# A change to a kernel

A Trainium2 kernel in raw Bass. Each change is traced through the code before it is run; then its result is given, and at the end why.

## The inputs

From the reference program:

~~~python
D_MODEL = 1024
BATCH = 1
SEQ = 128
DEPTH = 1
DEC_BATCH = 1
DEC_SEQ = 256
PAST_LEN = 128
GRID_W = 64
EPS = 1e-6
N_MOD = 6
A_HEADS = 8
A_HEAD_DIM = 64
A_V_DIM = 2 * A_HEAD_DIM
A_QK_W = A_HEADS * 2 * A_HEAD_DIM
A_V_W = A_HEADS * A_V_DIM
Q_BLOCK = 128
ROPE_BASE = 10000.0
S_INNER = 2 * D_MODEL
S_HEADDIM = 64
S_HEADS = S_INNER // S_HEADDIM
S_GROUPS = 4
S_HPG = S_HEADS // S_GROUPS
S_STATE = 128
S_CONV = 3
S_CHUNK = 128
S_CONV_CH = S_INNER + 2 * S_GROUPS * S_STATE
N_EXPERTS = 16
EC_FACTOR = 2
D_FF = 2 * D_MODEL
IN_SIZES = (A_QK_W, A_QK_W, A_V_W, S_INNER, S_CONV_CH, 2 * S_HEADS, 2 * D_MODEL)
IN_SPLIT = tuple(sum(IN_SIZES[:i + 1]) for i in range(len(IN_SIZES) - 1))
IN_WIDTH = sum(IN_SIZES)
kernel_name = 'hybrid_diffattn_ssd_ec_diffusion_step'
~~~

The reference program's inputs, by name, type and shape:

~~~text
x_prompt: float32 [1, 128, 1024]
x_sample: float32 [1, 256, 1024]
cache_k: float32 [1, 1, 128, 8, 128]
cache_v: float32 [1, 1, 128, 8, 128]
state_ssd: float32 [1, 1, 2, 32, 64, 128]
c: float32 [1, 1024]
c_ctx: float32 [1024]
w_ada: float32 [1, 1024, 6144]
b_ada: float32 [1, 6144]
g_pre_mix: float32 [1, 1024]
g_post_mix: float32 [1, 1024]
g_pre_ffn: float32 [1, 1024]
g_post_ffn: float32 [1, 1024]
w_in: float32 [1, 1024, 10304]
lam_q1: float32 [1, 64]
lam_k1: float32 [1, 64]
lam_q2: float32 [1, 64]
lam_k2: float32 [1, 64]
w_subln: float32 [1, 128]
conv_w: float32 [1, 3, 3072]
conv_b: float32 [1, 3072]
dt_bias: float32 [1, 2, 32]
a_log: float32 [1, 2, 32]
d_skip: float32 [1, 32]
w_ssd_norm: float32 [1, 2048]
w_o_attn: float32 [1, 1024, 1024]
w_o_ssd: float32 [1, 2048, 1024]
w_out: float32 [1, 1024, 1024]
w_router: float32 [1, 1024, 16]
w_gate: float32 [1, 16, 1024, 2048]
w_up: float32 [1, 16, 1024, 2048]
w_down: float32 [1, 16, 2048, 1024]
~~~

## The kernel

This version passes the check below. Parts that the changes do not touch are left out, as marked.

~~~python
import math
from contextlib import ExitStack
import numpy as np
import concourse.bass as bass
from concourse import mybir
F32 = mybir.dt.float32
U32 = mybir.dt.uint32
ALU = mybir.AluOpType
ACT = mybir.ActivationFunctionType
AX = mybir.AxisListType
P = 128
NT = 3
NTOK = NT * P
D = 1024
KT = D // P
EPS = 1e-6
CW = 512
A_HEADS, A_HD, A_VD = 8, 64, 128
S_INNER, S_HEADS, S_HD, S_GROUPS, S_STATE = 2048, 32, 64, 4, 128
S_HPG = S_HEADS // S_GROUPS
NE, CAP_P, CAP_S, D_FF = 16, 16, 32, 2048
CAP = CAP_P + CAP_S
HALF = P // 2
GE = 4
# ... lines 25 to 30 left out
FF_SLOTS = 6
# ... lines 32 to 53 left out
EC = 12
def by_partition(block):
    return block.reshape(KT, P, -1).transpose(1, 0, 2).reshape(P, -1)
def lay_out_small(inputs):
    def col(name):
        return np.asarray(inputs[name], np.float32).reshape(-1, P).T
    def row(name):
        return np.tile(np.asarray(inputs[name], np.float32).reshape(1, -1), (P, 1))
# ... lines 62 to 69 left out
    ck = np.asarray(inputs["cache_k"])[0, 0].transpose(2, 1, 0)[HEAD_ORDER]
    return {n: np.ascontiguousarray(a) for n, a in
            (("vectors", vectors), ("lam", lam), ("x_cm", x_cm), ("h0_cm", h0), ("ck_cm", ck))}
def lay_out_weights(inputs):
    mixer = np.empty((len(MIXER_CHUNKS), P, KT * CW), np.float32)
    for n, (_, name, c, k, _) in enumerate(MIXER_CHUNKS):
        block = np.asarray(inputs[name])[0, k * D:(k + 1) * D, c:c + CW]
        if name == "w_in" and c < V0:
# ... lines 78 to 91 stand in the diff
    c = np.zeros((P, C_END), np.float32)
    i = np.arange(P)
    c[:, C_ID:C_ID + P] = np.eye(P)
    c[:, C_TF:C_TF + P] = i[:, None] <= i[None, :]
    c[:, C_TB:C_TB + P] = i[:, None] >= i[None, :]
    half, nf = A_HD // 2, A_HD // 4
    c[:, C_ON:C_ON + P] = 1.0
    tok = np.arange(2 * P)
# ... lines 100 to 111 left out
        self.eng, self.sem, self.n = eng, sem, 0
# ... lines 113 to 117 left out
def build(nc, t_in, t_out, consts, scratch):
    ctx = ExitStack()
    with ctx:
        arena = ctx.enter_context(nc.sbuf_tensor("arena", [P, 53184], F32))
        psum = ctx.enter_context(nc.psum_tensor("psum", [P, 8, 512], F32))
        sems = {}
        def sem(name):
            if name not in sems:
                sems[name] = ctx.enter_context(nc.semaphore(name))
            return sems[name]
        def at(kib, *shape):
            n = int(np.prod(shape))
            off = int(kib * 256)
            assert off + n <= 53184, (kib, shape)
            v = arena[:, off:off + n]
            if len(shape) == 1:
                return v
            names = "abcd"[:len(shape)]
# ... lines 136 to 142 stand in the diff
        cos_t, sin_t = cst[:, C_COS:C_COS + 2 * P], cst[:, C_SIN:C_SIN + 2 * P]
        iota = cst[:, C_IO:C_IO + 2]
        sm = [101.0]
        def small(*shape):
            v = at(sm[0], *shape)
            sm[0] += int(np.prod(shape)) / 256
# ... lines 149 to 163 left out
        stat = small(48)
        neg_max, row_max, row_sum, inv_sum = small(2, 2), small(2, 2), small(2, 2), small(2, 2)
        route = small(8)
# ... lines 167 to 208 left out
        hT = at(122, 16, HALF)
        xe = at(126, KT, HALF)
# ... lines 211 to 218 left out
        early_6, early_7a, early_7b = at(178, KT, CW), at(194, 6, CW), at(130, 2, CW)
        early_8a, early_8b = at(170, 4, CW), at(146, 4, CW)
        y = at(134, NT, D)
        SG_p, SG_s = at(134, NE, CAP_S), at(136, 2, NE * CAP_S)
        S_s, S_p = at(140, 2, (NE - GE) * CAP_S), at(143, (NE - GE) * CAP_P)
        S0_s, S0_p = at(144, 2, GE * CAP_S), at(145, GE * CAP_P)
        idx0_s, idx0_p = at(145.25, GE * CAP_S), at(145.75, GE * CAP_P)
        idx_s, idx_p = at(154, NE * CAP_S), at(128, NE * CAP_P)
        x2T = at(146, KT, NTOK)
        xe0 = at(162, KT, GE, HALF)
        stage_s, stage_p = at(146, D), at(150, D)
        sq_out = at(166, D)
# ... lines 231 to 237 stand in the diff
        diag = at(203.75, 2, 4, P)
        yg = at(178, NT, D)
        mod_rows = at(89.25, 2, CW)
        weight_slot = {0: slots[0], 1: slots[1], 2: slots[2], 3: slots[3], "a": slots[4], "b": at(134, KT, CW)}
        last_sq = at(32, 2, NT, CW)
        mixer_w, expert_w, dt_cols = t_in["mixer_chunks"], t_in["expert_chunks"], t_in["dt_columns"]
        NM = len(MIXER_CHUNKS)
        chunk_no = {c[0]: n for n, c in enumerate(MIXER_CHUNKS)}
# ... lines 246 to 250 left out
        def beside(g, t):
            if g + 1 < S_GROUPS:
                return [[("x", g + 1, 0), ("x", g + 1, 1)], [("x", g + 1, 2), ("x", g + 1, 3), ("z", g + 1, 0)],
                        [("z", g + 1, 1), ("z", g + 1, 2)]][t]
            return [[("g", i) for i in range(3)], [("g", i) for i in range(3, 6)], [("g", 6), ("g", 7)]][t]
# ... lines 256 to 264 left out
        def modulations(i):
            return [work[i][1] for work in (middle, ending) if i in work and work[i][0] == "ada"]
# ... lines 267 to 281 stand in the diff
            n_p, n_x, n_f, n_t = [0], [0], [0], [0]
            x_ring = [4, 4, 0]
            AT["chunk_end"] = {}
            def p_written():
                pe.wait_ge(sem("p_free"), n_p[0])
            def x_written():
                pe.wait_ge(sem("x_free"), n_x[0])
# ... lines 289 to 296 left out
            def x_bank():
                n = n_x[0]
                n_x[0] += 1
                first, size, since = x_ring
# ... lines 301 to 315 left out
            def cm_tile(key, ct, src=None):
                src = h1T if src is None else src
# ... lines 318 to 334 left out
            def ada(n, b):
                w = chunk("ada", n)
                for k in range(KT):
                    q = k % 4
                    mm = pe.matmul(b[32 * q:32 * q + 32, :], cond[:, k, :], w[:, k, :], start=k < 4, stop=k >= 4,
                                   tile_position=(0, 32 * q))
# ... lines 341 to 354 left out
            def transposes(blocks):
                b = x_bank()
                at_ = 0
                for src in blocks:
                    rows, width = src.shape[0], int(np.prod(src.shape[1:]))
# ... lines 360 to 557 left out
            def scores(i):
                h, t = pairs[i]
                k0, kn = (0, P) if t == 0 else (P, NTOK)
# ... lines 561 to 726 left out
            def piece(kind, n):
                number = piece_no[kind, n]
                if number:
                    pe.wait_ge(sem("piece_free"), number)
                b = psum[:, 7]
                if kind == "index":
                    pe.wait_ge(sem("idx_ready"), 3 if n == "s" else 4)
                    src_ = idx_s if n == "s" else idx_p
                    mm = pe.matmul(b[:, 0:src_.shape[1]], ones[0:NE, :], src_[0:NE, :], start=True, stop=True)
                elif kind == "turn" and n < 2:
                    for q in range(4):
                        j, t = 2 * n + q // 2, q % 2
                        mm = pe.transpose(b[:, q * P:(q + 1) * P], SG_s[:, t, j * P:(j + 1) * P], ident)
                elif kind == "turn":
                    for j in range(NE // GE):
                        mm = pe.transpose(b[:, j * P:(j + 1) * P],
                                          SG_p[:, GE * j:GE * (j + 1), :].rearrange("p e c -> p (e c)"), ident)
                elif kind == "xe_s":
                    for t in (1, 2):
                        mm = pe.matmul(b[:, 0:(NE - GE) * CAP_S], x[:, t, n * P:(n + 1) * P], S_s[:, t - 1, :],
                                       start=t == 1, stop=t == 2)
                elif kind == "xe_p":
                    m_ = (NE - GE) * CAP_P
                    for q in range(2):
                        k = 2 * n + q
                        mm = pe.matmul(b[:, q * m_:(q + 1) * m_], x[:, 0, k * P:(k + 1) * P], S_p, start=True, stop=True)
                else:
# ... lines 754 to 848 stand in the diff
            sp.dma_start(x_cm.rearrange("p k n -> p (k n)"), t_in["x_cm"]).then_inc(sem("x_in"), 16)
            def used(*key):
                name, value = AT["chunk_end"][chunk_no[key]]
                sp.wait_ge(sem(name), value)
            for n in range(NM):
                slot, m = chunk_slot[n], last_in_slot[n]
                if slot in (2, 3) and m is None:
                    sp.wait_ge(sem("ssd_over"), 1)
                if m is not None:
# ... lines 858 to 903 stand in the diff
                sp.dma_start(dst, x[:, t, :]).then_inc(sem("x_stored"), 16)
            sp.wait_ge(sem("x_stored"), 16 * NT)
        n_store = [0]
        @block.gpsimd
        def _(pool):
            pool.dma_start(lam_in.rearrange("p a d -> p (a d)"), t_in["lam"]).then_inc(sem("lam_in"), 16)
            pool.dma_start(dt_w.rearrange("p k n -> p (k n)"), dt_cols).then_inc(sem("dtw_in"), 16)
            pool.memset(stat[:, 40:43], -0.5).then_inc(sem("pool_const"), 1)
            pool.wait_ge(sem("pool_const"), 1)
            def power(out, src, waits):
                pool.wait_ge(sem(waits[0]), waits[1])
                pool.tensor_tensor(out, src, stat[:, 40:41], ALU.pow).then_inc(sem("pow_done"), 1)
            def store(dst, src, waits):
                pool.wait_ge(sem(waits[0]), waits[1])
                n_store[0] += 1
                pool.dma_start(dst, src).then_inc(sem("stored"), 16)
            pool.wait_ge(sem("ms_ready"), 1)
            pool.tensor_tensor(stat[:, 0:3], stat[:, 4:7], stat[:, 40:43], ALU.pow).then_inc(sem("rstd_ready"), 1)
# ... lines 922 to 931 left out
            def load_h0(g):
                for d in range(2):
                    pool.dma_start(h0T[:, g % 2, d, :], t_in["h0_cm"][d, g]).then_inc(sem(f"h0_in_d{d}_{g % 2}"), 16)
# ... lines 935 to 980 left out
            pool.memset(xe0[:, :, :, CAP:HALF], 0.0).then_inc(sem("pads_zero"), 1)
            pool.memset(xe[:, :, CAP:HALF], 0.0).then_inc(sem("pads_zero"), 1)
            pool.memset(SG_p[:, :, CAP_P:CAP_S], 0.0).then_inc(sem("pads_zero"), 1)
# ... lines 984 to 987 left out
        def _(act):
# ... lines 989 to 1003 left out
            act.activation(cond_t[:, 0:16], vec_a[:, 80:96], ACT.Tanh, scale=0.5).then_inc(sem("cond_t"), 1)
            act.wait_ge(sem("x_in"), 16)
# ... lines 1006 to 1078 left out
            def distances(u):
                g, t = units[u]
                for d in range(2):
                    n = 2 * u + d
                    act.wait_ge(sem(f"cs_in{n % 4}"), 16 * (n // 4 + 1))
                    for h in range(S_HPG):
                        e_ = ebuf[:, n % 4, h, :]
                        last = act.activation(e_, e_, ACT.Identity, scale=-1.0,
                                              bias=cs[:, t, 32 * d + 8 * g + h:32 * d + 8 * g + h + 1])
                    last.then_inc(sem("d_ready"), 1)
            def decays(u):
                g, t = units[u]
                act.wait_ge(sem("far_ready"), u + 1)
                e_ = ebuf[:, 2 * (u % 2)].rearrange("p h l -> p (h l)")
                act.activation(e_, e_, ACT.Exp, scale=-1.0).then_inc(sem("e_ready"), 1)
                act.wait_ge(sem("x_free"), AT["cb"][u])
                for h in range(S_HPG):
                    last = act.activation(ebuf[:, 2 * (u % 2) + 1, h, :], cbm[:, u % 2, 0, :], ACT.Copy,
                                          scale=dt[:, t, 8 * g + h:8 * g + h + 1])
# ... lines 1098 to 1119 left out
            def filled(kind, n):
# ... lines 1121 to 1123 left out
                if kind in ("q", "k"):
# ... lines 1125 to 1129 left out
                    act.activation(rope_raw[:, i % 2, :], b[:, P:NTOK], ACT.Copy).then_inc(sem("f_free"), 1)
# ... lines 1131 to 1184 left out
            def l_exp(t):
                act.wait_ge(sem("lgm_ready"), TILES.index(t) + 1)
                act.activation(lg[:, t, :], lg[:, t, :], ACT.Exp, accum_out=l_sum[:, t:t + 1]).then_inc(sem("lge_ready"), 1)
# ... lines 1188 to 1199 left out
            def to_experts(half, cnd, o, cap):
                b = p_take()
                n_ = GE * cap
# ... lines 1203 to 1209 left out
            to_experts(0, 1, 0, CAP_S)
            to_experts(1, 1, 0, CAP_S)
            to_experts(1, 0, CAP_S, CAP_P)
            def diagonals(n):
                if n >= 2:
                    act.wait_ge(sem("piece_ready"), piece_no["gate", n - 2] + 1)
                cnd, j = n // 2, n % 2
# ... lines 1217 to 1255 stand in the diff
            n_x, n_t, n_c = [0], [0], [0]
            x_ring = [4, 4, 0]
            z_at = {}
            def x_take():
# ... lines 1260 to 1262 left out
                first, size, since = x_ring
# ... lines 1264 to 1288 left out
            for t in range(NT):
                dve.tensor_scalar(rdiag[:, t, :], ident, stat[:, t:t + 1], None, ALU.mult).then_inc(sem("rdiag_ready"), 1)
# ... lines 1291 to 1309 left out
            for half in range(2):
                ada_cm(2 * half)
                ada_cm(2 * half + 1)
                affine(aff1, 8, 0, 48, 4 * half, 4).then_inc(sem("aff1_ready"), 1)
                dve.wait_ge(sem("aff1_ready"), half + 1)
# ... lines 1315 to 1423 left out
            def farther(u):
                dve.wait_ge(sem("d_ready"), 2 * u + 2)
                e_ = ebuf[:, 2 * (u % 2)]
# ... lines 1427 to 1584 left out
            def diagonals(n):
                for q in range(4):
                    dve.tensor_scalar(diag[:, n % 2, q, :], ident, gpost[:, 4 * (n % 2) + q, n // 2:n // 2 + 1],
                                      None, ALU.mult).then_inc(sem("diag_ready"), 1)
# ... lines 1589 to 1610 left out
            def gated(t, j):
# ... lines 1612 to 1614 left out
                cols_ = slice(j * CW, (j + 1) * CW)
# ... lines 1616 to 1622 left out
            def x_new(t):
# ... lines 1624 to 1626 left out
                for j in range(2):
                    cols_ = slice(j * CW, (j + 1) * CW)
# ... lines 1629 to 1654 left out
            def columns(dst, experts, o, cap):
                iv = idx_f[0:NE, o:o + cap].unsqueeze(1).broadcast_to([NE, experts, cap])
                dve.tensor_tensor(dst[0:NE, :].rearrange("p (e c) -> p e c", c=cap), iv,
                                  wide(ident[0:NE, 0:experts], cap), ALU.mult).then_inc(sem("idx_ready"), 1)
# ... lines 1659 to 1716 left out
            dve.memset(lam_t[:, 5:6], 0.0).then_inc(sem("h_done"), 1)
            dve.memset(lam_t[:, 6:7], 0.0).then_inc(sem("h_done"), 1)
            x_settle()
            dve.memset(lam_t[:, 7:8], 0.0).then_inc(sem("hT_done"), 1)
# ... lines 1721 to 1723 left out
            def piece(kind, n):
                number = piece_no[kind, n]
                dve.wait_ge(sem("piece_ready"), number + 1)
# ... lines 1727 to 1747 left out
                elif kind == "xe_p":
                    m_ = (NE - GE) * CAP_P
                    for q in range(2):
                        k = 2 * n + q
                        last = dve.tensor_scalar(xeT[:, k, :, CAP_S:CAP], b[:, q * m_:(q + 1) * m_].rearrange("p (e c) -> p e c", c=CAP_P),
                                                 aff2[:, k, 0:1], aff2[:, KT + k, 0:1], ALU.mult, ALU.add)
# ... lines 1754 to 1810 stand in the diff
            done = 6 * (NE // GE - 1) + 3
# ... lines 1812 to 1827 stand in the diff
                dve.wait_ge(sem("last_sq_ready"), NT + n + 1)
                dve.tensor_scalar(stat[:, 24 + t:25 + t], y_sq(t, 0), EPS, y_sq(t, 1), ALU.add, ALU.add)\
                   .then_inc(sem("ms4_ready"), 1)
            c.settle()
            for t in TILES:
# ... lines 1833 to 1837 left out
def kernel(**inputs):
# ... lines 1839 to 1849 left out
    for name, a in given.items():
        arrays["in_" + name] = a
        t_in[name] = nc.dram_tensor("in_" + name, a.shape, f32, kind="ExternalInput").ap()
# ... lines 1853 to 1865 left out
~~~

## The check

Each version is built for the chip and then run in the instruction-level simulator with its race detector on. The run must end, and the outputs must be finite and agree with the reference within bounds. A version can fail by a data race, a semaphore race, a deadlock, NaN or inf, wrong values, a read of memory that it has not written, or a refusal by the build. The simulator fills memory that was never written with NaN and refuses most reads of bytes that still belong to an earlier tile.

## Change 1, to the kernel above

~~~diff
--- before.py
+++ after.py
@@ -78,14 +78,19 @@
             block = block.reshape(D, CW // P, P)[:, :, HEAD_ORDER].reshape(D, CW)
         mixer[n] = by_partition(block)
     gate, up, down = (np.asarray(inputs[n])[0] for n in ("w_gate", "w_up", "w_down"))
-    expert = np.empty((NE, EC, P, KT * CW), np.float32)
+    expert = np.empty((NE, EC // 2, P, 2, KT * CW), np.float32)
     for e in range(NE):
         for c in range(EC):
-            if c < 8:
-                block = (gate, up)[c % 2][e][:, (c // 2) * CW:(c // 2 + 1) * CW]
+            u, q = divmod(c, 2)
+            if c < 8 and not e:
+                block = (gate, up)[q][e][:, u * CW:(u + 1) * CW]
+            elif c < 8:
+                block = (gate, up)[u % 2][e][:, u // 2 * D + q * CW:u // 2 * D + (q + 1) * CW]
+            elif e in (0, NE - 1):
+                block = down[e][q * D:(q + 1) * D, (u - 4) * CW:(u - 3) * CW]
             else:
-                block = down[e][(c % 2) * D:(c % 2 + 1) * D, ((c - 8) // 2) * CW:((c - 8) // 2 + 1) * CW]
-            expert[e, c] = by_partition(block)
+                block = down[e][(u - 4) * D:(u - 3) * D, q * CW:(q + 1) * CW]
+            expert[e, u, :, q] = by_partition(block)
     dt = by_partition(np.asarray(inputs["w_in"])[0][:, DT0:DT0 + 64])
     return {"mixer_chunks": mixer, "expert_chunks": expert, "dt_columns": np.ascontiguousarray(dt)}
 def shape_constants():
@@ -136,7 +141,7 @@
             return v.rearrange(f"p ({' '.join(names)}) -> p {' '.join(names)}",
                                **{k: s for k, s in zip(names[1:], shape[1:])})
         slots = [at(16 * s, KT, CW) for s in range(FF_SLOTS)]
-        ff_slots = [slots[n] for n in (2, 1, 0, 3, 4, 5)]
+        slot_pairs = [at(32 * s, 2, KT * CW) for s in range(FF_SLOTS // 2)]
         cst = at(96, C_END)
         ident, tri_f, tri_b = cst[:, C_ID:C_ID + P], cst[:, C_TF:C_TF + P], cst[:, C_TB:C_TB + P]
         ones = cst[:, C_ON:C_ON + P]
@@ -231,7 +236,7 @@
         ysq_out = at(162, 2, CW)
         h_sb = at(156, 2, 2 * P)
         sg = at(158, 2, 2 * P)
-        Gs_cur, Gp_cur = at(160, 2 * P), at(161, P)
+        h_wide, sg_wide = at(156, CW), at(158, CW)
         Gb = at(170, 2, D)
         xeT = at(178, KT, NE - GE, CAP)
         Gt_p, Gt_s = at(196, 4, P), at(198, 4, 2 * P)
@@ -267,15 +272,23 @@
         TILES = (1, 2, 0)
         pieces = [("index", "s"), ("index", "p"), ("turn", 0), ("turn", 1), ("turn", 2)]
         pieces += [("xe_s", k) for k in range(KT)] + [("xe_p", n) for n in range(KT // 2)]
-        beside_experts = {(0, n // 6, n % 6): p for n, p in enumerate(pieces, 4)}
+        beside_experts = {(n // 6, n % 6): p for n, p in enumerate(pieces, 4)}
         n_dispatch = len(beside_experts)
-        beside_experts.update({(NE // GE - 1, 1 + n // 2, 1 + 3 * (n % 2)): ("gate", n) for n in range(4)})
+        beside_experts.update({(NE - 3 + n // 2, 1 + 3 * (n % 2)): ("gate", n) for n in range(4)})
         piece_no = {p: n for n, (_, p) in enumerate(sorted(beside_experts.items()))}
         def y_sq(t, half):
             n = {0: 44, 1: 28, 2: 30}[t] + half
             return stat[:, n:n + 1]
-        def of_group(g, r, per, add):
-            return per * g + add if r is None else r * per + (per + add)
+        FIRST_PAIR = 11
+        def place(n):
+            if n == 15:
+                return "ff_early6", 2, early_6
+            s_, count = ((n - 9) % FF_SLOTS, 2) if n < 15 else ((n - 16) % FF_SLOTS, 3)
+            return f"ff_slot{s_}", count, slots[s_]
+        def pair_place(m):
+            return (m - FIRST_PAIR) % (FF_SLOTS // 2), (m - FIRST_PAIR) // (FF_SLOTS // 2) + 1
+        def combine_banks(g):
+            return (0, 2, 7), (1, 3, 4) if g == NE // GE - 1 else (4, 5, 6)
         block = ctx.enter_context(nc.Block())
         @block.tensor
         def _(pe):
@@ -754,95 +767,159 @@
                     pe.wait_ge(sem("diag2_ready"), 4 * (n + 1))
                     mm = pe.matmul(b[:, :], ones, diag[:, n % 2].rearrange("p q r -> p (q r)"), start=True, stop=True)
                 mm.then_inc(sem("piece_ready"), 1)
-            def group(g, r=None):
-                first, final = g == 0, g == NE // GE - 1
-                def N(per, add):
-                    return of_group(g, r, per, add)
-                def combine(half):
-                    if not half:
-                        pe.wait_ge(sem("Gcur_ready"), N(1, 1))
-                        if first:
-                            pe.wait_ge(sem("piece_free"), n_dispatch)
-                    pe.wait_ge(sem(f"d_free{half}"), N(GE, GE + 1))
-                    if final and half:
-                        pe.wait_ge(sem("piece_free"), len(piece_no))
-                    if final and half:
-                        pe.wait_ge(sem("staged"), 1)
-                    for n, t in enumerate(TILES):
-                        bank = ((0, 1, 3), (2, 4, 7))[half][n]
-                        cols_ = slice(half * CW, (half + 1) * CW)
-                        if t:
-                            mm = pe.matmul(psum[:, bank, :], Gs_cur[:, (t - 1) * P:t * P], stage_s[:, cols_], start=True, stop=True)
-                        else:
-                            mm = pe.matmul(psum[:, bank, :], Gp_cur, stage_p[:, cols_], start=True, stop=True)
-                        mm.then_inc(sem("comb_ready"), 1)
-                for i in range(GE):
-                    if not first:
-                        pe.wait_ge(sem("xe_ready"), N(GE, i + 1 - GE))
-                    x_in = xe0[:, :, i, :] if first else xe
-                    def h_to_cm(j):
-                        pe.wait_ge(sem("h_done"), N(16, 4 * i + j + 3))
-                        pe.wait_ge(sem("hT_done"), N(16, 4 * i + j + 1))
-                        for a in range(2):
-                            mm = pe.transpose(psum[:, 4, a * P:(a + 1) * P], h_sb[:, j % 2, a * P:(a + 1) * P], ident)
-                        mm.then_inc(sem("hT_psum"), 1)
-                    for c in range(12):
-                        early = first and i == 0
-                        s = (c + 2) % FF_SLOTS if early and c < 6 else (c + 5) % FF_SLOTS
-                        if not first and i == 0 and c == 0:
-                            pe.wait_ge(sem("comb_done"), N(6, -3))
-                        if not first and i == 0 and c == 3:
-                            pe.wait_ge(sem("comb_done"), N(6, 0))
+            def piece_after(e, u):
+                if (e, u) in beside_experts:
+                    piece(*beside_experts[e, u])
+            def combine(g, half):
+                final = g == NE // GE - 1
+                pe.wait_ge(sem("stage_written"), 17 + half if final else GE * g + 5)
+                if final and half:
+                    pe.wait_ge(sem("staged"), 1)
+                if not half:
+                    pe.wait_ge(sem("piece_free"), len(piece_no) if final else n_dispatch)
+                for n, t in enumerate(TILES):
+                    bank = combine_banks(g)[half][n]
+                    cols_ = slice(half * CW, (half + 1) * CW)
+                    if t:
+                        mm = pe.matmul(psum[:, bank, :], Gt_s[:, g, (t - 1) * P:t * P], stage_s[:, cols_], start=True, stop=True)
+                    else:
+                        mm = pe.matmul(psum[:, bank, :], Gt_p[:, g, :], stage_p[:, cols_], start=True, stop=True)
+                    mm.then_inc(sem("comb_ready"), 1)
+            def first_expert():
+                x_in = xe0[:, :, 0, :]
+                def h_to_cm(j):
+                    pe.wait_ge(sem("h_done"), j + 3)
+                    pe.wait_ge(sem("hT_done"), j + 1)
+                    for a in range(2):
+                        mm = pe.transpose(psum[:, 4, a * P:(a + 1) * P], h_sb[:, j % 2, a * P:(a + 1) * P], ident)
+                    mm.then_inc(sem("hT_psum"), 1)
+                for c in range(EC):
+                    if c == 8:
+                        h_to_cm(3)
+                        pe.wait_ge(sem("hT_done"), 5)
+                    if c in (6, 7, 8):
+                        pe.wait_ge(sem(f"ff_early{c}"), 16 if c == 6 else 32)
+                        w = early_6
+                    elif c < 6:
+                        pe.wait_ge(sem(f"ff_slot{c}"), 16)
+                        w = slots[c]
+                    else:
+                        name, count, w = place(c)
+                        pe.wait_ge(sem(name), 16 * count)
+                    if c < 8:
+                        j, up = c // 2, c % 2
+                        bank, src, k0 = 2 * up + (j + 1) % 2, x_in, 0
+                        if not up:
+                            pe.wait_ge(sem("h_done"), j + 1)
+                    else:
+                        j, up = (c - 8) // 2, c % 2
+                        bank, src, k0 = 5 + j, hT, KT * up
+                    opens, closes = c < 8 or not up, c < 8 or up
+                    for k in range(KT):
+                        w_k = w[:, k]
+                        if c == 7:
+                            w_k = early_7a[:, k] if k < 6 else early_7b[:, k - 6]
                         if c == 8:
-                            h_to_cm(3)
-                            pe.wait_ge(sem("hT_done"), N(16, 4 * i + 5))
-                        w = ff_slots[s]
-                        if early and c in (6, 7, 8):
-                            pe.wait_ge(sem(f"ff_early{c}"), 16 if c == 6 else 32)
-                            w = early_6
-                        elif early and c < 6:
-                            pe.wait_ge(sem(f"ff_slot{s}"), 16)
-                        else:
-                            pe.wait_ge(sem(f"ff_slot{s}"), N(128, 32 * i + 16 * (2 + (c - 9) // 6)))
-                        if c < 8:
-                            j, up = c // 2, c % 2
-                            bank, src, k0 = 2 * up + (j + 1) % 2, x_in, 0
-                            if not up:
-                                pe.wait_ge(sem("h_done"), N(16, 4 * i + j + 1))
-                        else:
-                            j, up = (c - 8) // 2, c % 2
-                            bank, src, k0 = 5 + j, hT, KT * up
-                            if not up:
-                                pe.wait_ge(sem(f"d_free{j}"), N(GE, i + 1))
-                        opens, closes = c < 8 or not up, c < 8 or up
-                        for k in range(KT):
-                            w_k = w[:, k]
-                            if early and c == 7:
-                                w_k = early_7a[:, k] if k < 6 else early_7b[:, k - 6]
-                            if early and c == 8:
-                                w_k = early_8a[:, k] if k < 4 else early_8b[:, k - 4]
-                            if early and c == 0 and k == 4:
-                                p_written()
-                            if early and c == 1 and k == 0:
-                                x_written()
-                            for q in range(2):
-                                mm = pe.matmul(psum[HALF * q:HALF * (q + 1), bank, 0:2 * P], src[:, k0 + k, :],
-                                               w_k[:, 2 * P * q:2 * P * (q + 1)], start=bool(opens and k == 0),
-                                               stop=bool(closes and k == KT - 1), tile_position=(0, HALF * q))
-                        if c < 8:
-                            mm.then_inc(sem("gu_ready" if up else "ff_used"), 1)
-                            if up and j:
-                                h_to_cm(j - 1)
-                        else:
-                            mm.then_inc(sem(f"d_ready{j}" if up else "ff_used"), 1)
-                        if up and (g, i, c // 2) in beside_experts:
-                            piece(*beside_experts[g, i, c // 2])
-                        if i == GE - 1 and c >= 10:
-                            combine(c - 10)
-            group(0)
-            with pe.Fori(0, NE // GE - 2) as r:
-                group(None, r)
-            group(NE // GE - 1)
+                            w_k = early_8a[:, k] if k < 4 else early_8b[:, k - 4]
+                        if c == 0 and k == 4:
+                            p_written()
+                        if c == 1 and k == 0:
+                            x_written()
+                        for q in range(2):
+                            mm = pe.matmul(psum[HALF * q:HALF * (q + 1), bank, 0:2 * P], src[:, k0 + k, :],
+                                           w_k[:, 2 * P * q:2 * P * (q + 1)], start=bool(opens and k == 0),
+                                           stop=bool(closes and k == KT - 1), tile_position=(0, HALF * q))
+                    if c < 8:
+                        mm.then_inc(sem("gu_ready" if up else "ff_used"), 1)
+                        if up and j:
+                            h_to_cm(j - 1)
+                    else:
+                        mm.then_inc(sem(f"d_ready{j}" if up else "ff_used"), 1)
+                    if up:
+                        piece_after(0, c // 2)
+            def unit(m):
+                if m >= FIRST_PAIR:
+                    p, count = pair_place(m)
+                    pe.wait_ge(sem(f"ff_pair{p}"), 16 * count)
+                    return slots[2 * p], slots[2 * p + 1]
+                for n in (2 * m, 2 * m + 1):
+                    name, count, _ = place(n)
+                    pe.wait_ge(sem(name), 16 * count)
+                return place(2 * m)[2], place(2 * m + 1)[2]
+            def into_hidden(e, u, up):
+                w = unit(6 * e + 2 * u + up)
+                x_in = xe0[:, :, e, :] if e < GE else xe
+                for k in range(KT):
+                    for q in range(2):
+                        mm = pe.matmul(psum[HALF * q:HALF * (q + 1), 2 * up + 1 - u, :], x_in[:, k, :], w[q][:, k, :],
+                                       start=k == 0, stop=k == KT - 1, tile_position=(0, HALF * q))
+                mm.then_inc(sem("up_ready" if up else "gate_ready"), 1)
+            def hidden_turned(e, u):
+                pe.wait_ge(sem("hid_ready"), 2 * e - 1 + u)
+                if e > 1 or u:
+                    pe.wait_ge(sem("hid_copied"), 2 * e - 2 + u)
+                for n in range(4):
+                    mm = pe.transpose(psum[:, 4, n * P:(n + 1) * P], h_wide[:, n * P:(n + 1) * P], ident)
+                mm.then_inc(sem("hid_turned"), 1)
+            def out_of_hidden(e, u):
+                w = unit(6 * e + 4 + u)
+                pe.wait_ge(sem("hid_copied"), 2 * e - 1 + u)
+                pe.wait_ge(sem("stage_written"), e + 1)
+                for k in range(KT):
+                    for q in range(2):
+                        mm = pe.matmul(psum[HALF * q:HALF * (q + 1), 5 + e % 2, :], hT[:, KT * u + k, :], w[q][:, k, :],
+                                       start=bool(not u and k == 0), stop=bool(u and k == KT - 1), tile_position=(0, HALF * q))
+                mm.then_inc(sem("down_ready" if u else "down_half"), 1)
+            def last_half(j, part):
+                if not part:
+                    pe.wait_ge(sem("hid_copied"), 2 * NE - 2)
+                    pe.wait_ge(sem("stage_written"), NE)
+                w = unit(6 * NE - 2 + j)[part]
+                for k in range(KT):
+                    if j and part and k % 4 == 0:
+                        pe.wait_ge(sem(f"ff_last{k // 4}"), 16)
+                    for q in range(2):
+                        mm = pe.matmul(psum[HALF * q:HALF * (q + 1), 6 - j, 0:2 * P], hT[:, KT * part + k, :],
+                                       w[:, k, 2 * P * q:2 * P * (q + 1)], start=bool(not part and k == 0),
+                                       stop=bool(part and k == KT - 1), tile_position=(0, HALF * q))
+                if part:
+                    mm.then_inc(sem(f"d_ready{j}"), 1)
+            def expert(e):
+                if e > 1:
+                    pe.wait_ge(sem("hid_ready"), 2 * e - 2)
+                if e >= GE:
+                    pe.wait_ge(sem("xe_ready"), e - GE + 1)
+                into_hidden(e, 0, 0)
+                if e % GE == 0:
+                    combine(e // GE - 1, 0)
+                    combine(e // GE - 1, 1)
+                piece_after(e, 0)
+                into_hidden(e, 0, 1)
+                piece_after(e, 1)
+                if e % GE == 0:
+                    pe.wait_ge(sem("comb_done"), 6 * (e // GE))
+                into_hidden(e, 1, 0)
+                hidden_turned(e, 0)
+                piece_after(e, 2)
+                into_hidden(e, 1, 1)
+                piece_after(e, 3)
+                if e < NE - 1:
+                    out_of_hidden(e, 0)
+                    hidden_turned(e, 1)
+                    piece_after(e, 4)
+                    out_of_hidden(e, 1)
+                    piece_after(e, 5)
+                else:
+                    hidden_turned(e, 1)
+                    last_half(0, 0)
+                    last_half(0, 1)
+                    last_half(1, 0)
+                    combine(NE // GE - 1, 0)
+                    last_half(1, 1)
+                    combine(NE // GE - 1, 1)
+            first_expert()
+            for e in range(1, NE):
+                expert(e)
         @block.sync
         def _(sp):
             sp.dma_start(vecs, t_in["vectors"]).then_inc(sem("vec_in"), 16)
@@ -858,46 +935,66 @@
                     name, value = AT["chunk_end"][m]
                     sp.wait_ge(sem(name), value)
                 sp.dma_start(weight_slot[slot].rearrange("p k n -> p (k n)"), mixer_w[n]).then_inc(sem(f"w_in_slot{slot}"), 16)
-            def load(e, c, s):
-                sp.dma_start(ff_slots[s].rearrange("p k n -> p (k n)"), expert_w[e, c]).then_inc(sem(f"ff_slot{s}"), 16)
-            def load_early(c, dst, k0):
+            def load(n, s):
+                sp.dma_start(slots[s].rearrange("p k n -> p (k n)"), expert_w[n // EC, n % EC // 2, :, n % 2])\
+                  .then_inc(sem(f"ff_slot{s}"), 16)
+            def load_early(c, dst, k0, n=None):
                 n_ = dst.shape[1]
-                sp.dma_start(dst.rearrange("p k n -> p (k n)"), expert_w[0, c, :, k0 * CW:(k0 + n_) * CW])\
+                n = c if n is None else n
+                sp.dma_start(dst.rearrange("p k n -> p (k n)"), expert_w[n // EC, n % EC // 2, :, n % 2, k0 * CW:(k0 + n_) * CW])\
                   .then_inc(sem(f"ff_early{c}"), 16)
-            def wait_used(e, c):
+            def chunk_used_up(c):
                 if c >= 8 and c % 2:
-                    sp.wait_ge(sem(f"d_ready{(c - 8) // 2}"), e + 1)
+                    sp.wait_ge(sem(f"d_ready{(c - 8) // 2}"), 1)
                 elif c % 2:
-                    sp.wait_ge(sem("gu_ready"), e * 4 + (c // 2 + 1))
+                    sp.wait_ge(sem("gu_ready"), c // 2 + 1)
                 else:
-                    sp.wait_ge(sem("ff_used"), e * 6 + (c // 2 + 1))
+                    sp.wait_ge(sem("ff_used"), c // 2 + 1)
+            def unit_used_up(m):
+                e, u = divmod(m, 6)
+                if u < 4:
+                    sp.wait_ge(sem("up_ready" if u % 2 else "gate_ready"), 2 * e - 1 + u // 2)
+                else:
+                    sp.wait_ge(sem("down_ready" if u == 5 else "down_half"), e)
             used("o_attn", 0)
-            load(0, 0, 2)
+            load(0, 0)
             sp.wait_ge(sem("x_ready"), AT["aT_last"])
-            load(0, 2, 4)
+            load(4, 4)
             used("o_attn", 1)
-            load(0, 1, 3)
+            load(3, 3)
             sp.wait_ge(sem("attn_over"), 1)
-            load(0, 3, 5)
+            load(5, 5)
             load_early(7, early_7a, 0)
             load_early(6, early_6, 0)
             used("out", 0)
-            load(0, 4, 0)
+            load(2, 2)
             used("out", 1)
-            load(0, 5, 1)
+            load(1, 1)
             load_early(7, early_7b, 6)
             sp.wait_ge(sem("yg_ready"), 6)
             load_early(8, early_8a, 0)
             sp.wait_ge(sem("x_free"), AT["routed"])
             load_early(8, early_8b, 4)
-            for n in range(9, 24):
-                m = n - 9 if n < 15 else n - 6
-                wait_used(m // 12, m % 12)
-                load(n // 12, n % 12, (n + 5) % FF_SLOTS)
-            with sp.Fori(2, NE) as e:
-                for c in range(12):
-                    wait_used(e - 1 if c < 6 else e, (c - 6) % 12)
-                    load(e, c, (c + 5) % FF_SLOTS)
+            for n in range(9, 15):
+                chunk_used_up(n - 9)
+                load(n, n - 9)
+            chunk_used_up(6)
+            load_early(6, early_6, 0, 15)
+            for n in range(16, 22):
+                if n < 19:
+                    chunk_used_up(n - 7)
+                else:
+                    unit_used_up(6 if n < 21 else 7)
+                load(n, n - 16)
+            for m in range(FIRST_PAIR, 6 * NE):
+                p, _ = pair_place(m)
+                unit_used_up(m - 3)
+                if m < 6 * NE - 1:
+                    sp.dma_start(slot_pairs[p], expert_w[m // 6, m % 6]).then_inc(sem(f"ff_pair{p}"), 16)
+            sp.dma_start(slots[2 * p].rearrange("p k n -> p (k n)"), expert_w[NE - 1, 5, :, 0]).then_inc(sem(f"ff_pair{p}"), 16)
+            for h in range(2):
+                sp.dma_start(slots[2 * p + 1][:, 4 * h:4 * h + 4].rearrange("p k n -> p (k n)"),
+                             expert_w[NE - 1, 5, :, 1, 4 * h * CW:4 * (h + 1) * CW]).then_inc(sem(f"ff_last{h}"), 16)
             for n, t in enumerate(TILES):
                 sp.wait_ge(sem("out_ready"), n + 1)
                 dst = t_out["xs"][0, (t - 1) * P:t * P, :] if t else t_out["xp"][0]
@@ -1217,39 +1314,42 @@
                 for q in range(4):
                     act.activation(diag[:, n % 2, q, :], ident, ACT.Copy,
                                    scale=gpost[:, KT + 4 * j + q, cnd:cnd + 1]).then_inc(sem("diag2_ready"), 1)
+            def staged(e, bank, width, c0, qs=(0, 1)):
+                i = e % GE
+                for q in qs:
+                    for dst, lo in ((stage_s, 0), (stage_p, CAP_S)):
+                        cp = act.activation(dst[CAP_S * i:CAP_S * (i + 1), c0 + q * width:c0 + (q + 1) * width],
+                                            psum[HALF * q + lo:HALF * q + lo + CAP_S, bank, 0:width], ACT.Copy)
+                cp.then_inc(sem("stage_written"), 1)
+            for j in range(4):
+                act.wait_ge(sem("gu_ready"), j + 1)
+                act.wait_ge(sem("h_done"), j + 1)
+                act.activation(sg[:, j % 2, :], psum[:, (j + 1) % 2, 0:2 * P], ACT.Silu).then_inc(sem("sg_ready"), 1)
             for j in range(2):
-                act.activation(route[:, 4 + j:5 + j], stat[:, 32 + j:33 + j], ACT.Copy).then_inc(sem(f"d_free{j}"), 1)
-            def group(g, r=None):
-                first, final = g == 0, g == NE // GE - 1
-                def N(per, add):
-                    return of_group(g, r, per, add)
-                for i in range(GE):
-                    if final and i == 1:
-                        diagonals(0)
-                        diagonals(1)
-                    for j in range(4):
-                        act.wait_ge(sem("gu_ready"), N(16, 4 * i + j + 1))
-                        act.wait_ge(sem("h_done"), N(16, 4 * i + j + 1))
-                        act.activation(sg[:, j % 2, :], psum[:, (j + 1) % 2, 0:2 * P], ACT.Silu).then_inc(sem("sg_ready"), 1)
-                        if final and i == 2 and j < 2:
-                            diagonals(2 + j)
-                    for j in range(2):
-                        act.wait_ge(sem(f"d_ready{j}"), N(GE, i + 1))
-                        for q in range(1 if final and i == GE - 1 and j else 2):
-                            c0 = j * CW + q * 2 * P
-                            for dst, lo in ((stage_s, 0), (stage_p, CAP_S)):
-                                cp = act.activation(dst[CAP_S * i:CAP_S * (i + 1), c0:c0 + 2 * P],
-                                                    psum[HALF * q + lo:HALF * q + lo + CAP_S, 5 + j, 0:2 * P], ACT.Copy)
-                        cp.then_inc(sem(f"d_free{j}"), 1)
-                        if final and i == GE - 1:
-                            for n, t in enumerate(TILES):
-                                act.wait_ge(sem("comb_done"), N(6, 3 * j + n + 1))
-                                act.activation(last_sq[:, j, t, :], y[:, t, j * CW:(j + 1) * CW], ACT.Square, scale=D ** -0.5,
-                                               accum_out=y_sq(t, j)).then_inc(sem("last_sq_ready"), 1)
-            group(0)
-            with act.Fori(0, NE // GE - 2) as r:
-                group(None, r)
-            group(NE // GE - 1)
+                act.wait_ge(sem(f"d_ready{j}"), 1)
+                staged(0, 5 + j, 2 * P, j * CW)
+            act.wait_ge(sem("h_done"), 6)
+            for e in range(1, NE):
+                if e == NE - 3:
+                    diagonals(0)
+                    diagonals(1)
+                for u in range(2):
+                    act.wait_ge(sem("gate_ready"), 2 * e - 1 + u)
+                    if e > 1 or u:
+                        act.wait_ge(sem("hid_ready"), 2 * e - 2 + u)
+                    act.activation(sg_wide, psum[:, 1 - u, :], ACT.Silu).then_inc(sem("sg_wide_ready"), 1)
+                    if e == NE - 2:
+                        diagonals(2 + u)
+                if e < NE - 1:
+                    act.wait_ge(sem("down_ready"), e)
+                    staged(e, 5 + e % 2, CW, 0)
+            for j in range(2):
+                act.wait_ge(sem(f"d_ready{j}"), 2)
+                staged(NE - 1, 6 - j, 2 * P, j * CW, (0,) if j else (0, 1))
+                for n, t in enumerate(TILES):
+                    act.wait_ge(sem("comb_done"), 6 * (NE // GE - 1) + 3 * j + n + 1)
+                    act.activation(last_sq[:, j, t, :], y[:, t, j * CW:(j + 1) * CW], ACT.Square, scale=D ** -0.5,
+                                   accum_out=y_sq(t, j)).then_inc(sem("last_sq_ready"), 1)
         @block.vector
         def _(dve):
             c = Count(dve, sem("dve_step"))
@@ -1754,57 +1854,59 @@
                 else:
                     last = dve.tensor_copy(Gb[:, n // 2, (n % 2) * CW:(n % 2 + 1) * CW], b[:, :])
                 last.then_inc(sem("piece_free"), 1)
-            def group(g, r=None):
-                first, final = g == 0, g == NE // GE - 1
-                def N(per, add):
-                    return of_group(g, r, per, add)
-                def hidden_to_cm(i, j):
-                    dve.wait_ge(sem("hT_psum"), N(16, 4 * i + j + 1))
-                    dve.tensor_copy(hT[:, 4 * j:4 * j + 4, :].rearrange("p (q a) s -> p a q s", a=2),
-                                    psum[:, 4, 0:2 * P].rearrange("p (a q s) -> p a q s", a=2, q=2)).then_inc(sem("hT_done"), 1)
-                def beside(i, s):
-                    if (g, i, s) in beside_experts:
-                        piece(*beside_experts[g, i, s])
-                def combined(half):
-                    for n, t in enumerate(TILES):
-                        dve.wait_ge(sem("comb_ready"), N(6, 3 * half + n + 1))
-                        acc = y[:, t, half * CW:(half + 1) * CW]
-                        bank = psum[:, ((0, 1, 3), (2, 4, 7))[half][n], :]
-                        if first:
-                            dve.tensor_copy(acc, bank).then_inc(sem("comb_done"), 1)
-                        else:
-                            dve.tensor_tensor(acc, acc, bank, ALU.add).then_inc(sem("comb_done"), 1)
-                for i in range(GE):
-                    if not first:
-                        e_ = of_group(g, r, GE, i - GE)
-                        from_ = xeT[:, :, e_, :] if final else xeT[:, :, bass.ds(e_, 1), :].rearrange("p a b c -> p a (b c)")
-                        dve.tensor_copy(xe[:, :, 0:CAP], from_).then_inc(sem("xe_ready"), 1)
-                    if i == GE - 1:
-                        if r is None:
-                            dve.tensor_copy(Gs_cur, Gt_s[:, g, :])
-                            gp = dve.tensor_copy(Gp_cur, Gt_p[:, g, :])
-                        else:
-                            dve.tensor_copy(Gs_cur, Gt_s[:, bass.ds(r + 1, 1), :].rearrange("p a t -> p (a t)"))
-                            gp = dve.tensor_copy(Gp_cur, Gt_p[:, bass.ds(r + 1, 1), :].rearrange("p a t -> p (a t)"))
-                        gp.then_inc(sem("Gcur_ready"), 1)
-                    for j in range(4):
-                        dve.wait_ge(sem("sg_ready"), N(16, 4 * i + j + 1))
-                        dve.tensor_tensor(h_sb[:, j % 2, :], sg[:, j % 2, :], psum[:, 2 + (j + 1) % 2, 0:2 * P], ALU.mult)\
-                           .then_inc(sem("h_done"), 1)
-                        if j:
-                            hidden_to_cm(i, j - 1)
-                        beside(i, j)
-                    hidden_to_cm(i, 3)
-                    if i < GE - 1:
-                        beside(i, 4)
-                        beside(i, 5)
-                combined(0)
-                if not final:
-                    combined(1)
-            group(0)
-            with dve.Fori(0, NE // GE - 2) as r:
-                group(None, r)
-            group(NE // GE - 1)
+            def piece_after(e, u):
+                if (e, u) in beside_experts:
+                    piece(*beside_experts[e, u])
+            def combined(g, half):
+                for n, t in enumerate(TILES):
+                    dve.wait_ge(sem("comb_ready"), 6 * g + 3 * half + n + 1)
+                    acc = y[:, t, half * CW:(half + 1) * CW]
+                    bank = psum[:, combine_banks(g)[half][n], :]
+                    if g == 0:
+                        dve.tensor_copy(acc, bank).then_inc(sem("comb_done"), 1)
+                    else:
+                        dve.tensor_tensor(acc, acc, bank, ALU.add).then_inc(sem("comb_done"), 1)
+            def first_hidden_to_cm(j):
+                dve.wait_ge(sem("hT_psum"), j + 1)
+                dve.tensor_copy(hT[:, 4 * j:4 * j + 4, :].rearrange("p (q a) s -> p a q s", a=2),
+                                psum[:, 4, 0:2 * P].rearrange("p (a q s) -> p a q s", a=2, q=2)).then_inc(sem("hT_done"), 1)
+            for j in range(4):
+                dve.wait_ge(sem("sg_ready"), j + 1)
+                dve.tensor_tensor(h_sb[:, j % 2, :], sg[:, j % 2, :], psum[:, 2 + (j + 1) % 2, 0:2 * P], ALU.mult)\
+                   .then_inc(sem("h_done"), 1)
+                if j:
+                    first_hidden_to_cm(j - 1)
+                piece_after(0, j)
+            first_hidden_to_cm(3)
+            piece_after(0, 4)
+            piece_after(0, 5)
+            def hidden(e, u):
+                dve.wait_ge(sem("sg_wide_ready"), 2 * e - 1 + u)
+                dve.wait_ge(sem("up_ready"), 2 * e - 1 + u)
+                dve.tensor_tensor(h_wide, sg_wide, psum[:, 3 - u, :], ALU.mult).then_inc(sem("hid_ready"), 1)
+            def hidden_to_cm(e, u):
+                dve.wait_ge(sem("hid_turned"), 2 * e - 1 + u)
+                dve.tensor_copy(hT[:, KT * u:KT * (u + 1), :].rearrange("p (q n) s -> p n q s", q=2),
+                                psum[:, 4, :].rearrange("p (n q s) -> p n q s", n=4, q=2)).then_inc(sem("hid_copied"), 1)
+            for e in range(1, NE):
+                if e % GE == 0:
+                    combined(e // GE - 1, 0)
+                    combined(e // GE - 1, 1)
+                piece_after(e, 0)
+                hidden(e, 0)
+                piece_after(e, 1)
+                hidden_to_cm(e, 0)
+                piece_after(e, 2)
+                hidden(e, 1)
+                if e == GE - 1:
+                    dve.wait_ge(sem("piece_free"), n_dispatch)
+                if GE - 1 <= e < NE - 1:
+                    dve.tensor_copy(xe[:, :, 0:CAP], xeT[:, :, e + 1 - GE, :]).then_inc(sem("xe_ready"), 1)
+                piece_after(e, 3)
+                hidden_to_cm(e, 1)
+                piece_after(e, 4)
+                piece_after(e, 5)
+            combined(NE // GE - 1, 0)
             def times_gate(t, half):
                 cols_ = slice(half * CW, (half + 1) * CW)
                 return dve.tensor_tensor(yg[:, t, cols_], y[:, t, cols_], Gb[:, min(t, 1), cols_], ALU.mult)
@@ -1812,16 +1914,16 @@
             dve.wait_ge(sem("comb_done"), done)
             for t in TILES:
                 c.do(times_gate(t, 0))
-            dve.wait_ge(sem("d_ready1"), NE)
+            dve.wait_ge(sem("d_ready1"), 2)
             i, q = GE - 1, 1
             for dst, lo in ((stage_s, 0), (stage_p, CAP_S)):
                 last = dve.tensor_copy(dst[CAP_S * i:CAP_S * (i + 1), CW + q * 2 * P:CW + (q + 1) * 2 * P],
-                                       psum[HALF * q + lo:HALF * q + lo + CAP_S, 6, 0:2 * P])
+                                       psum[HALF * q + lo:HALF * q + lo + CAP_S, 5, 0:2 * P])
             last.then_inc(sem("staged"), 1)
             for n, t in enumerate(TILES):
                 dve.wait_ge(sem("comb_ready"), done + n + 1)
                 acc = y[:, t, CW:D]
-                dve.tensor_tensor(acc, acc, psum[:, (2, 4, 7)[n], :], ALU.add).then_inc(sem("comb_done"), 1)
+                dve.tensor_tensor(acc, acc, psum[:, combine_banks(NE // GE - 1)[1][n], :], ALU.add).then_inc(sem("comb_done"), 1)
             for n, t in enumerate(TILES):
                 dve.wait_ge(sem("comb_done"), done + n + 1)
                 c.do(times_gate(t, 1))
~~~

### Trace

1. Hunks in order.
 - Expert layout becomes `[NE, EC//2, P, 2, KT*CW]`, with new column splits per expert.
 - `ff_slots` goes and `slot_pairs` (32 KiB each) arrives.
 - `Gs_cur/Gp_cur` are replaced by `h_wide, sg_wide` at 156 and 158 KiB.
 - `beside_experts` is keyed (e, u). `place`, `pair_place` and `combine_banks` are new.
 - PE: `first_expert`, then `expert(e)` fully unrolled, with semaphores gate_ready, up_ready, hid_*, stage_written and down_*.
 - SP: loads by chunk, then pairs, then halves.
 - ACT: `staged` and wide Silu. DVE: `hidden`, `hidden_to_cm`, xe copies, `combined`, tail on bank 5.

2. Layout. For e=0 and c<8, unit u holds gate and up of column block u, as chunks 2u and 2u+1, which `first_expert` reads as c//2 and c%2. For e≥1, unit u<4 has matrix u%2, columns u//2*1024+q*512, and `into_hidden(e,u,up)` takes unit 2u+up, so half u and matrix up agree. Down for middle experts: unit 4+u carries rows u*1024 and columns q*512, and `out_of_hidden` uses hT[KT*u+k] with output half q. For e=0 and 15: unit 4+j has columns j*512 and row half q, matching k0=KT*up and `last_half(j, part)`.

3. hT order. The middle hidden at half u sits as h_wide[64q+s, col], hidden index u*1024+q*512+col. The transpose of block n gives column q*64+s; the copy writes hT[8u+4q+n]. Its k index is q*512+n*128, consistent with by_partition rows. For e=0, hT[4j+2q+a] is j*512+q*256+a*128, matching w_k[:, 256q:].

4. Chunk slots. Chunks 0..5 use slots[c] with count 16; SP loads 0,4,3,5,2,1 into the same numbers. The first four mixer slots are guarded by `used(...)`, "a" by the `x_ready` wait: chunk→slot pairs were before load(0,0,2) to ff_slots[2]=slots[0]; load(0,2,4)→slots[4], chunk 4 now; load(0,1,3)→slots[3]; (0,3,5)→slots[5]; (0,4,0)→slots[2]; (0,5,1)→slots[1]. Physical slots and waits are identical in order; only chunk numbers move. PE consumes in slot order 0..5, so later arrival only delays. No cycle: does SP's out-wait depend on experts? No; those are mixer events.

5. Later chunks. n=9..14 go to slots 0..5, after chunk n-9 is used: gu_ready or ff_used counts 1..3. Chunk 6 used: ff_used ≥4; then early_6 gets n=15, ff_early6 count 2. But chunk 8 uses early_8a/8b, not early_6, so nothing overlaps. n=16..18 enter slots 0..2 after chunks 9, 10, 11 are used: d_ready0≥1, ff_used≥(10//2+1)=6, d_ready1≥1. ff_used increments come at c=0,2,4,6,8,10, six in all. n=19,20 wait unit 6 (gate_ready≥1), n=21 unit 7 (up_ready≥1). Unit 6 is chunks 12,13 in slots 3,4; unit 7 is 14 (slot 5) and 15 (early_6). n=19→slot3, 20→4, 21→5. `place(16..21)` returns count 3 and the right slot: each had loads n<6, 9..14, 16..21. Good. Units 8..10 are chunks 16..21.

6. Pairs. m=11 → p=0 (slots 0,1) after unit 8 (chunks 16,17 in slots 0,1). m=12 → p=1 (slots 2,3), after unit 9. m=13 → p=2, after unit 10. unit_used_up(8): e=1,u=2 gate_ready≥2. unit 10: down_half≥1; unit 11: down_ready≥1. m=95: p=84%3=0, count 29, after unit 92, e=15,u=2: gate_ready≥30. Gate increments total 30. The half load to slots[0] gives ff_pair0 its 29th. Part 1 chunk: slot 1, `ff_last0/1`. `last_half(1,0)` uses unit(95)[0]. Reading expert_w[..., :, 0] of shape [P, 4096] suits. The pair load is [P,2,4096] to [P,2,4096]. Fine.

7. PSUM banks. first_expert: gates 0/1, ups 2/3, transposes 4, down 5/6. `into_hidden` bank is 2*up+1-u: u=0 gate 1, up 3; u=1 gate 0, up 2. ACT reads 1-u and DVE 3-u: same. Expert 1 gate in bank 1: last ACT read of bank 1 in expert 0 is j=2, and j=2 also DVE up bank 3. The waits through h_to_cm(3) need h_done≥6 (j+3=6). What makes h_done reach 6? The two lam_t memsets put h_done at 2 initially, so h_done 6 means all four products done. Bank 0/2 likewise. Good.

 For e≥2, `hid_ready ≥2e-2` implies both products of e-1 done, hence sg reads of banks 0/1 too. Within e, up bank 3 follows. Bank 4: hidden_turned(1,0) has no hid_copied wait. The last user of bank 4 is h_to_cm(3), copied by hT_done 5, waited at c==8. Closed.

8. Combine banks. g<3: half 0 in (0,2,7), half 1 in (1,3,4) apply if g==3 by Python precedence? `return (0, 2, 7), (1, 3, 4) if g == 3 else (4, 5, 6)` parses as tuple ((0,2,7), ((1,3,4) if last else (4,5,6))). So g<3 uses halves (0,2,7) and (4,5,6).

 combine runs at e=4 after gate into bank 1. Banks 0,2: previous hidden(3,1) done by hid_ready≥2e-2. Bank 7: piece_free≥n_dispatch. n_dispatch is 17, pieces at sequence 4..20: (0,4)…(3,2). Bank 4: last is hidden_to_cm(3,1), waited in out_of_hidden(3,1) hid_copied≥6. Banks 5,6: down of e=3 in bank 6, e=2 in bank 5. stage_written≥GE*g+5=5 at g=0: expert 0 gives two increments, e=1,2,3 one each, so 5 covers e=3. Good. Then comb_done≥6 before `into_hidden(e,1,0)` covers banks 0,2,4,5,6. Bank 3 is untouched.

 Does DVE reach combined before hidden(4,0)? Yes, comb_ready comes from PE before the wait. The pieces at e=4: none. Gate pieces: (13,1),(13,4),(14,1),(14,4); none after combine(2) at e=12 are outstanding, and bank 7 was drained.

9. Stage overwrite: ACT staged(4) writes rows 0:32 of stage; combine(0) read them on PE. down_ready≥4 comes after comb_done≥6, so ordered. Is `staged` for e=0 the first write of stage at 146/150 KiB? x2T at 146 and xe0 at 162 are other tiles; early_8a/8b cover 170 and 146. early_8b is read by chunk 8, k≥4, on PE; staged(0) waits d_ready0, PE after. Idx_s at 154, S0 at 144. stage_p 150..154 is inside early_8b 146..154. Ok. stage row partitions 32*i, from PSUM 64q+lo; legal starts.

10. sg_wide at 158..160 and h_wide at 156..158 equal sg and h_sb footprints. h_wide first written in hidden(1,0) by DVE: h_to_cm(3) read h_sb; DVE waited hT_psum 4 in first_hidden_to_cm(3). sg_wide first written by ACT after h_done≥6. For later u ACT waits hid_ready≥2e-2+u, DVE's previous product. h_wide overwritten at (e,u): PE's transpose done? DVE had hidden_to_cm(e,u-1) waiting hid_turned. Good.

 hT overwrite: hidden_to_cm(e,0) writes hT[0:8], read by out_of_hidden(e-1,0). DVE waits hid_turned from PE later in order than those matmuls; PE completes in order. For e=1: first expert reads complete before. Good.

11. Bank 5/6 by e: out_of_hidden(e) waits stage_written≥e+1, i.e. expert e-1 staged (e=1: 2, both halves). Combine apart, bank 5+e%2 was last used by e-2 for e≥2. last_half banks 6 and 5 with e=15: waits stage_written≥`NE`=16: after e=14 count is 16 (2+14). Good. ACT staged(15) with 6-j: bank 6, then 5. ACT q=0 and DVE q=1 of bank 5: different quadrants 0/1 and 2/3. Combine(3,0): stage_written≥17; d_ready0=2 after last_half(0,1). combine(3,1): stage_written≥18 plus staged. Banks (0,2,7): piece_free all 21. Banks 0,2 free by hid_copied; (1,3,4) free too; bank 4 drained by hid_copied 30 in last_half.

 d_ready0 for stage_s column j halves: combine(3,0) reads columns 0:512 while ACT writes columns 512+; disjoint.

12. xe. DVE copies xeT[e-3] into xe at e=3..14, after hidden(e,1). Do PE reads of xe for expert e finish before? DVE waits up_ready≥2e, the last into_hidden of e. At e=3 experts use xe0; fine. 12 increments; PE waits e-3 for e=4..15. xeT has 12 entries. The xe_p pieces write xeT on DVE itself; the `piece_free≥17` wait covers them. The increment of the last piece (3,2) precedes it in DVE order. xe_ready raised.
 The write of sg/h for e=0 is unchanged. `y` at 134..146: combined(0) copies, at e=4; SG_p/S_s readers are pieces, finished by piece_free 17. But early_7b at 130 was consumed in e=0, and S0 at 144 before it.
 early_6 reload (178..194) with chunk 15 overlaps xeT = at(178, 8, 12, 48), 4608 floats = 18 KiB, 178..196. xe_s pieces write xeT from DVE at which point? Pieces in order: index s,p at (0,4),(0,5); turn 0..2 at (1,0),(1,1),(1,2); xe_s 0 at (1,3). Chunk 15 is the second half of unit 7, read by into_hidden(1,0,1), between piece (1,0) and (1,1). piece_ready for xe_s 0 follows unit 7's matmuls on PE. So DVE's first xeT write follows the read.

13. Gt_p/Gt_s at 196 and 198: turn pieces write them; early_7a at 194..206 was used by chunk 7, before. diag at 203.75 is after Gt_s (4 KiB: 198..202). PE reads Gt at combine(0), ordered by piece_free≥17. Gs index order g is as before. Gate pieces: `diagonals(0)` of ACT at e=13 needs nothing of DVE; n=2,3 wait piece_ready for gate 0,1, at (13,1) and (13,4), before ACT's e=14 u=0 action; PE gate piece 0 waits diag counts raised by ACT at start of e=13. DVE's `diagonals` (diag_ready) placement is left out. Does ACT's start of e=13 happen before PE needs it? ACT order: staged(12) first, requiring down_ready 12: done by PE. No cycle. Gate 2 at (14,1): ACT issues sg_wide for (14,0), then diagonals(2) waits gate 0; then PE piece (14,1) waits diag2. Gate 3 at (14,4): ACT diagonals(3) after u=1. Fine. Gb at 170..178 overwrites early_8a and xe0 (162..174): last xe0 read at e=3.

14. Deadlock check at e=1: PE into_hidden(1,0,0), piece (1,0) which waits piece_free; DVE runs pieces 4,5 at (0,4),(0,5), then (1,0), then hidden. PE's next piece (1,1) waits piece 0's free on DVE after hidden(1,0), whose inputs PE already issued. PE hidden_turned(1,0) before piece (1,2); DVE: piece(1,1), hidden_to_cm, piece(1,2), hidden(1,1), piece(1,3). PE (1,2) precedes into_hidden(1,1,1); consistent. At e=4, the combine wait needs stage_written 5 from ACT: ACT at e=3 staged after its sg for u=1. No cycle. At e=15, tail on DVE: combined(3,0), times_gate, then d_ready1≥2, from last_half(1,1), which follows combine(3,0). Fine.

 last_sq at 32..44 KiB = slots 2's first 12 KiB, written after comb_done for (3,0), raised on DVE. Slots 2,3 (pair 1) hold m=93 (82%3=1): unit 93 is up(15,1), consumed. last_half(1) uses slots 0,1, below 32 KiB. Closed. m=94 uses pair 2 at slots 4,5.

15. Weighing. No step leaves a fault open. The riskiest access is the reload of `early_6` with chunk 15 beside xeT, closed by piece order on PE; next is combine's use of banks 4, 5 and 6, closed by `hid_copied`, `stage_written` and `comb_done`. Race-detector strictness about transitively ordered semaphores and the left-out early waits remain the residual risk. The forecast is that the version passes.

Verdict before the run: it passes the check (chance of passing: 77 in 100).

### Result

The version passed the check. It also gave the right result on a Trainium2 chip.

## Why change 1 passed

A near version failed with a data race:

~~~text
RaceCondition: Single-core race (core 0)
READ(arena) without proper synchronization with prior op WRITE(arena) which is DVE instruction #998, but this READ is only synchronized with DVE instructions through #996.
[cut]
~~~

From that version to this one:

~~~diff
--- before.py
+++ after.py
@@ -1899,4 +1899,6 @@
                 piece_after(e, 2)
                 hidden(e, 1)
+                if e == GE - 1:
+                    dve.wait_ge(sem("piece_free"), n_dispatch)
                 if GE - 1 <= e < NE - 1:
                     dve.tensor_copy(xe[:, :, 0:CAP], xeT[:, :, e + 1 - GE, :]).then_inc(sem("xe_ready"), 1)
~~~

The fragile place is the first refill of `xe`, at e = 3. DVE's later dispatch pieces write `xeT`; the last, `("xe_p", 3)`, falls at (3, 2). Then come only `hidden(3, 1)` and `dve.tensor_copy(xe[:, :, 0:CAP], xeT[:, :, e + 1 - GE, :])`.

Both accesses are on VectorE. The Trainium skill's VectorE page states that the DRAIN does not make a same-engine read-after-write safe. The message shows the checker applying that rule. The same page measured that one intervening DVE op also removes the staleness, and `hidden(3, 1)` stands between here, but the checker asks for a semaphore.

The line that holds is `dve.wait_ge(sem("piece_free"), n_dispatch)`: 5 + 8 + 4 = 17 pieces, each ending in an increment of `piece_free`.

Without the wait, PE's `piece` at (3, 2) had waited only for `piece_free` 16, and `up_ready` carried that order back to DVE; the 17th piece stayed uncovered. The near version lacks exactly this wait and reports an arena READ behind DVE WRITE #998, synchronized only through #996. The pair is likely the `xe` copy and a write of that last piece.

The old kernel copied only after `combined` of group 0, whose `comb_ready` followed PE's `pe.wait_ge(sem("piece_free"), n_dispatch)`. The change moves the first copy ahead of that combine. The version passed in the simulator and gave the right result on the chip; the near version on a chip is not run.

The trace in hindsight. The forecast was right. Step 12 decided it: it named the `piece_free≥17` wait as covering the `xeT` writes, though its added remark that the increment "precedes it in DVE order" would not suffice without that wait.

Step 13 is false in "xe0 (162..174)": 8·4·64 floats are 8 KiB, so `xe0` ends at 170 and does not overlap `Gb`.

Step 14 is false in "piece 0's free on DVE after hidden(1,0)": `piece_after(e, 0)` stands before `hidden(e, 0)`.

The pass settles step 15's doubt about transitive ordering for this version in the simulator. The remark about early mixer waits rested on left-out lines.

To carry over. When a change moves a VectorE read ahead of a wait that used to order it indirectly, look for a semaphore wait covering the last VectorE write of those bytes, because queue order alone does not make the read safe.
